# A change to a kernel

A Trainium2 kernel in raw Bass. Each change is traced through the code before it is run; then its result is given, and at the end why.

## The inputs

From the reference program:

~~~python
D_MODEL = 1024
BATCH = 1
SEQ = 1024
DEPTH = 1
GRID_W = 64
CTX_LEN = 256
MIX_W = D_MODEL
GDN_W = MIX_W // 2
GDN_DK = 128
GDN_DV = 128
GDN_HEADS = GDN_W // GDN_DV
SSM_W = MIX_W - GDN_W
SSM_HEADDIM = 64
SSM_HEADS = SSM_W // SSM_HEADDIM
SSM_GROUPS = 2
SSM_STATE = 128
SHORT_CONV = 3
CHUNK = 64
D_FF = ((8 * D_MODEL // 3 + 127) // 128) * 128
FFN_CONV = 3
EPS = 1e-6
GDN_SPLITS = (GDN_HEADS * GDN_DK, GDN_HEADS * GDN_DK, GDN_HEADS * GDN_DV, GDN_W, 2 * GDN_HEADS, 2 * GDN_HEADS)
SSM_SPLITS = (SSM_W, SSM_W, SSM_GROUPS * SSM_STATE, SSM_GROUPS * SSM_STATE, 2 * SSM_HEADS)
IN_DIM = sum(GDN_SPLITS) + sum(SSM_SPLITS)
GDN_CONV_CH = 2 * GDN_HEADS * GDN_DK + GDN_HEADS * GDN_DV
SSM_CONV_CH = SSM_W + 2 * SSM_GROUPS * SSM_STATE
D_RNN = 1024
RNN_BLOCKS = 8
RNN_BLOCK_W = D_RNN // RNN_BLOCKS
CONV_W = 4
LRU_C = 8.0
N_HEADS = 8
QK_NOPE = 128
QK_ROPE = 64
QK_DIM = QK_NOPE + QK_ROPE
V_DIM = 128
Q_LORA = 256
KV_LORA = 256
ROPE_THETA = 10000.0
Q_BLOCK = 128
def setup_inputs(seed=0):
    out = dict(first_inputs(seed))
    for name, value in second_inputs(seed + 1).items():
        if name != "x":
            out[name + "_2"] = value
    return out
def setup_inputs(seed=0):
    import zlib
    import numpy as np
    out = dict(_drawn_inputs(seed))
    spreads = {}
    factors = {'ctx': 3.374,
     'c_ctx': 3.836,
     'gdn_norm_g': 2.763,
     'ssm_conv_b': 3.003,
     'ssm_norm_g': 2.704,
     'ffn_conv_b': 3.46,
     'lru_ba_2': 64.0,
     'lru_bx_2': 38.251,
     'q_norm_g_2': 4.246,
     'kv_norm_g_2': 2.754,
     'qk_norm_q_g_2': 4.05,
     'qk_norm_k_g_2': 4.253,
     'router_bg_2': 18.594,
     'router_be_2': 15.554,
     'conv_b_2': 4.267}
    for name, (base, spread) in spreads.items():
        noise = np.random.default_rng([zlib.crc32(name.encode()), seed]).standard_normal(out[name].shape)
        drawn = base * np.exp(spread * noise) if base else spread * noise
        out[name] = jnp.asarray(drawn.astype(out[name].dtype))
    for name, factor in factors.items():
        out[name] = (out[name] * factor).astype(out[name].dtype)
    return out
~~~

## The kernel

This version passes the check below. Parts that the changes do not touch are left out, as marked.

~~~python
import numpy as np
from contextlib import ExitStack, contextmanager
import concourse.bass as bass
from concourse import mybir
from concourse.alu_op_type import AluOpType as ALU
F32 = mybir.dt.float32
I32 = mybir.dt.int32
U32 = mybir.dt.uint32
ACT = mybir.ActivationFunctionType
AX = mybir.AxisListType
P = 128
BANK = 512
D = 1024
KT = D // P
SEQ, CTX = 1024, 256
NX, NC = SEQ // P, CTX // P
# ... lines 17 to 19 left out
GH, SH, SG = 4, 8, 2
SP = 64
GW = GH * P
# ... lines 23 to 28 left out
NH, NOPE, ROPE, DV = 8, 128, 64, 128
QK = NOPE + ROPE
LORA = 256
LT = LORA // P
NG, EPG = 8, 8
NE = NG * EPG
# ... lines 35 to 64 left out
class Chain:
    def __init__(self, eng, sem, base=0):
        self.eng, self.sem, self.base, self.n = eng, sem, base, 0
    def __call__(self, instruction):
        instruction.then_inc(self.sem, 1)
        self.n += 1
        self.eng.wait_ge(self.sem, self.base + self.n)
STAGE_NUMBERS = iter(range(1 << 30))
@contextmanager
def stage(nc, *names):
    number = next(STAGE_NUMBERS)
    sems = [nc.alloc_semaphore(f"{n}_s{number}") for n in names]
# ... lines 77 to 97 left out
def front(nc, S, io, x_stage, h, high, low, pj):
    GROUP, N_W, N_U, FIRST = BANK, 3, 3, 4
    with ExitStack() as ctx, stage(
            nc, *[f"rows_in{t}" for t in range(NT)], *[f"w_in{b}" for b in range(N_W)], "silu_done", "cleared", "group_done", "group_taken",
            "selected", "squared", "rooted", "inverted", "raw_turned", "raw_taken", "raw_stored",
            "scaled", "turned", "taken", "high_done", "low_done", "small_in", "first_in", "w_high_done", "chain") as sems:
# ... lines 104 to 117 left out
        with nc.Block() as block:
            @block.sync
            def _(sp):
                for t in range(NT):
                    src = io["ctx"][t * P:(t + 1) * P, :] if t < NC else io["x"][(t - NC) * P:(t - NC + 1) * P, :]
# ... lines 123 to 210 left out
            def _(dve):
# ... lines 212 to 224 left out
                def factor(t, at, g, to):
# ... lines 226 to 247 left out
SLOTS = NT + NC
# ... lines 249 to 274 left out
        self.raw, self.high, self.low = [tile(f"first_{n}", P) for n in ("raw", "high", "low")]
def projections(nc, S, io, tri, high, low, pj):
    tiles = projection_tiles()
    MODS, M0 = 4 * KT, 2 * KT
    N, RING = len(tiles), 4
# ... lines 280 to 282 left out
    turned = [m for m, t in enumerate(tiles) if t.turns]
    stored = [m for m, t in enumerate(tiles) if t.feat is not None]
    convs = [m for m, t in enumerate(tiles) if t.conv is not None]
    with ExitStack() as ctx, stage(
# ... lines 287 to 292 left out
        chunk_done, free = sems[4:7], sems[7:10]
        (convolved, activated, squared, summed, norms_taken, rooted, turn_done, turn_free) = sems[10:18]
        feat_out, tok_out = sems[18:22], sems[22:24]
        small_turned, small_taken, gates_in, act_done, gates_done, cols_full, cols_taken, cols_exp, rows_turned, rows_taken, record_done, gates_out, zeroed, mod_in0, mod_in1, c_in, c_ready, mod_used, chain = sems[24:]
        mod_in = [mod_in0, mod_in1]
        tile = lambda n, shape: ctx.enter_context(nc.sbuf_tensor(f"pj_{n}", shape, F32))
        bank = lambda n: ctx.enter_context(nc.psum_tensor(f"pj_{n}", [P, BANK], F32))
# ... lines 300 to 315 left out
        ps = [bank(f"ps{c}") for c in range(3)]
# ... lines 317 to 326 left out
        with nc.Block() as block:
            @block.sync
            def _(sp):
# ... lines 330 to 338 left out
                def store(m):
                    t, src = tiles[m], act_t[m % RING]
# ... lines 341 to 469 left out
            def _(act):
                def taken(m, c):
                    act.wait_ge(chunk_done[c], uses_before(m, c) + 1)
                def keep_turned(m, which):
                    t = tiles[m]
                    b = count(turned, m) % 2
                    for u in which:
# ... lines 477 to 482 left out
                        if t.conv is not None and 2 * GH <= t.conv < NQKV:
                            act.wait_ge(rooted, 1)
                            for i, a in enumerate(range(a0, a1)):
                                last = nc.scalar.activation(tok[b][:, a, :], ps_t[n % 2][:, i * P:(i + 1) * P], ACT.Copy,
                                                            scale=key_norm[:, t.conv - 2 * GH, a:a + 1])
# ... lines 488 to 565 left out
            def _(dve):
# ... lines 567 to 588 left out
                def decay_columns():
                    dve.wait_ge(cols_full, 1)
                    for d in range(2):
                        part = lambda n: ps_b[d][:, n * 12 * NT:(n + 1) * 12 * NT].rearrange("p (t h) -> p t h", h=12)
                        to = lambda at: small[:, :, d, at:at + 12]
# ... lines 594 to 622 left out
                for m, t in enumerate(tiles):
                    if t.conv is not None:
# ... lines 625 to 631 left out
                        row, out = raw[:, m % 2, :], con[:, m % 2, a:W2 - 1]
# ... lines 633 to 685 left out
        self.S, self.H = tile(f"S{d}", GW), tile(f"H{d}", GW)
# ... lines 687 to 691 left out
def recurrences(nc, S, acc):
    names = DIRECTION_SEMS
    with ExitStack() as ctx, stage(nc, *[f"{n}_{d}" for d in range(2) for n in names], "chain", "zeroed",
                                *GATE_SEMS) as sems:
        sem = [DirectionSems(sems[d * len(names):(d + 1) * len(names)]) for d in range(2)]
        chain, zeroed = sems[2 * len(names):2 * len(names) + 2]
# ... lines 698 to 701 left out
        bank = [[ctx.enter_context(nc.psum_tensor(f"bk{d}{n}", [P, BANK], F32)) for n in "abcd"] for d in range(2)]
# ... lines 703 to 755 left out
        with nc.Block() as block:
# ... lines 757 to 969 left out
            def _(act):
# ... lines 971 to 1001 left out
                def gate_roots(n):
# ... lines 1003 to 1008 left out
                    nc.scalar.activation(ss_of(n, 4, 1), ss_of(n, 4, 1), ACT.Sqrt, bias=S.vec[:, e0:e0 + 1],
                                         scale=1.0 / GW).then_inc(g_rooted, 1)
# ... lines 1011 to 1314 left out
def rounded(ap):
    return ap.bitcast(mybir.dt.float32r)
# ... lines 1317 to 1320 left out
        self.high, self.x, self.low = high, x, low
# ... lines 1322 to 1330 left out
def mix_out(nc, S, io, acc, mix, h, w_first, ff_parts, xT, spare, stream, ps_ff):
    FIRST = SEQ // (2 * P)
    with ExitStack() as ctx, stage(nc, "in0", "in1", "w_in0", "w_in1", "w_high_done", "w_split", "x_weighted", "y_gated", "o_gated", "summed",
# ... lines 1334 to 1340 left out
        x_in, x_out = moved[:KT], moved[KT:]
# ... lines 1342 to 1366 left out
        with nc.Block() as block:
# ... lines 1368 to 1510 left out
            def _(act):
# ... lines 1512 to 1518 left out
                def roots(j):
# ... lines 1520 to 1523 left out
                    nc.scalar.activation(ss[:, j % 2, 4:5], ss[:, j % 2, 4:5], ACT.Sqrt, bias=S.vec[:, e0:e0 + 1],
                                         scale=1.0 / GW).then_inc(rooted, 1)
# ... lines 1526 to 1574 left out
            def _(dve):
                link = Chain(dve, chain)
                ts, tt, stt = nc.vector.tensor_scalar, nc.vector.tensor_tensor, nc.vector.scalar_tensor_tensor
                def gated(j):
# ... lines 1579 to 1656 left out
class Tables:
    def __init__(self, at, first):
        row = lambda n, i: at(f"tables_{n}", [P, SEQ], first + i * SEQ * 4)
        self.rot, self.kr, self.factor = row("rot", 0), row("kr", 1), row("factor", 2)
        self.tok = at("tables_tok", [P, 2 * NX], first + 3 * SEQ * 4)
def feed_forward(nc, S, io, parts, h, hidden, gu, xT, u, spare, stream, ps, tables, w_head, place):
    GATED, sets = 2 * FT, 4
    PARTS = [(0, 8), (8, 7), (15, 7)]
# ... lines 1665 to 1678 left out
    with ExitStack() as ctx, stage(nc, "w_in0", "w_in1", "high_taken", "w_split", "tile_done", "free0", "free1", "free2", "free3", "convolved", "activated", "zeroed", "slot_read", "hid_high", "hid_low", "x_in",
# ... lines 1680 to 1687 left out
        w_in, free = [w_in0, w_in1], [free0, free1, free2, free3]
# ... lines 1689 to 1696 left out
        both = tile("ff_gains", [P, KT])
# ... lines 1698 to 1700 left out
        rot, kr, factor, tok = tables.rot, tables.kr, tables.factor, tables.tok
        ang, k, z, ints = gu[:, 18, :], gu[:, 19, :], gu[:, 21, :], gu[:, 20, :].bitcast(I32)
        lat, sq = spare, place
# ... lines 1704 to 1707 left out
        halves = lambda ap: ap.rearrange("p (a c) -> p a c", a=2)
        lat_ps = [ps[N % sets], ps[(N + 1) % sets]]
        SPREAD, SUMS, LAT_SUMS = ps[(N + 2) % sets], ps[(N + 3) % sets][:, 0, :], ps[(N + 3) % sets][:, 1, :]
        with nc.Block() as block:
# ... lines 1712 to 1748 left out
            def _(pe):
# ... lines 1750 to 1756 left out
                for t in range(N):
                    n = weights(t)[1]
                    part = (t - GATED) // KT
                    src = h if t < GATED else hidden.part(*PARTS[part])
# ... lines 1761 to 1851 left out
            def _(act):
# ... lines 1853 to 1889 left out
                def latent(i):
# ... lines 1891 to 1893 left out
                    if i == 0:
                        to, gain = z, S.vec[:, kg:kg + 1]
                    else:
                        g = (VEC["kv_norm_g_2"][0], VEC["q_norm_g_2"][0])[(i - 1) // LT] + (i - 1) % LT
                        to, gain = lat[:, i - 1, :], S.vec[:, g:g + 1]
# ... lines 1899 to 1913 left out
            def _(dve):
# ... lines 1915 to 1946 left out
                for t in range(GATED, N):
# ... lines 1948 to 1955 left out
                    if t >= NORM:
                        wait_taken(dve, t)
                        ts(u.x[:, m, :], xT[:, m, :], both[:, m:m + 1], None, ALU.mult).then_inc(u_formed, 1)
# ... lines 1959 to 1978 left out
                tt(st[:, 2, :], st[:, 1, :], S.first_norm[:, :], ALU.mult).then_inc(scaled, 1)
                link(tt(den[:, 0, :], den[:, 0, :], den[:, 1, :], ALU.mult))
                link(ts(den[:, 0, :], den[:, 0, :], EPS, None, ALU.mult))
                dve.wait_ge(scaled, 1)
# ... lines 1983 to 1992 left out
                dve.wait_ge(spread, 1)
                nc.vector.tensor_copy(halves(factor[:, :]), SPREAD[:, :, :]).then_inc(factor_out, 1)
                dve.wait_ge(turned, 1)
# ... lines 1996 to 1999 left out
                tt(halves(kr[:, :]), SPREAD[:, :, :], halves(factor[:, :]), ALU.mult).then_inc(kr_done, 1)
# ... lines 2001 to 2008 left out
                for m in range(LT):
                    tt(halves(lat[:, m, :]), halves(lat[:, m, :]), SPREAD[:, :, :], ALU.mult)
                dve.wait_ge(q_summed, LT)
                link(stt(den[:, 2, :], SUMS[:, 2 * NX:3 * NX], 1.0 / LORA, den[:, 0, :], ALU.mult, ALU.add))
                link(stt(den[:, 2, :], SUMS[:, 3 * NX:4 * NX], 1.0 / LORA, den[:, 2, :], ALU.mult, ALU.add))
                ts(tok[:, 0:NX], den[:, 2, :], EPS, None, ALU.mult)
HEAD_UNITS = [("q", 0), ("q", 1), ("q_rope", 0), ("q_rope", 1), ("k", 0), ("k", 1), ("v", 0), ("v", 1), ("spread", 0), ("spread", 1)]
UNITS_AT = {0: (0, 1), 1: (2, 3), 2: (4, 5), 3: (6,), 4: (7,), 5: (8, 9)}
# ... lines 2017 to 2039 stand in the diff
        pT = [tile("pT_large", [P, SEQ]), tile("pT_small", [P, BANK])]
        st, norm = tile("st", [P, 2, 4]), tile("norm", [P, 2, 2 * NX])
        one, mask = tile("one", [P, P]), tile("mask", [P, P])
        sc = [bank("sc_large", 2), bank("sc_small")]
        tr, po, pj = bank("tr", 2), bank("po"), [bank(f"pj{b}") for b in range(2)]
        q_n, q_r, k_n, k_r = [lambda h, i=i: qk[:, h % 2, i, :] for i in range(4)]
        half = lambda c: slice(c * BANK, (c + 1) * BANK)
        with nc.Block() as block:
            @block.sync
            def _(sp):
                for h in range(1, NH):
                    if h >= 3:
                        sp.wait_ge(unit_done, UPH * (h - 2) + 8)
                    sp.dma_start(w[h % 2][:, :, :, :], io["w_head"][h]).then_inc(w_in[h % 2], 16)
            @block.tensor
            def _(pe):
                def head_unit(h, j):
# ... lines 2057 to 2061 left out
                    if n >= 2:
                        pe.wait_ge(free[n % 2], n // 2)
# ... lines 2064 to 2090 left out
                def scores(u):
# ... lines 2092 to 2095 left out
                    if u >= 2:
                        pe.wait_ge(exp_done, u - 1)
# ... lines 2098 to 2149 left out
            def _(act):
                def head_unit(h, j):
                    kind, c = HEAD_UNITS[j]
                    n = UPH * h + j
                    src = pj[n % 2]
                    if kind in ("q", "k"):
                        i, to, g = {"q": (0, q_n, "q_g_nope"), "k": (2, k_n, "k_g_nope")}[kind]
# ... lines 2157 to 2159 left out
                        last.then_inc(free[n % 2], 1)
                        if c == 1:
                            act.wait_ge(free[n % 2], n // 2 + 1)
                            act.sem_inc(squared, 1)
                    elif kind == "q_rope":
                        act.wait_ge(unit_done, n + 1)
                        nc.scalar.activation(sq[0:ROPE, 1, half(c)], src[0:ROPE, :], ACT.Square).then_inc(rope_squared, 1)
                        if c == 1:
                            act.wait_ge(rope_squared, 2 * (h + 1))
                            act.sem_inc(squared, 1)
# ... lines 2170 to 2172 left out
                def exponential(u):
                    h, b = units[u]
                    n = (b + 1) * P
                    act.wait_ge(max_done, u + 1)
                    if u >= 2:
                        act.wait_ge(turned, u - 1)
                    nc.scalar.activation(p[u % 2][:, 0:n], sc[u % 2][:, 0:n], ACT.Exp, bias=st[:, u % 2, 1:2],
                                         scale=norm[:, h % 2, b:b + 1], accum_out=st[:, u % 2, 2:3]).then_inc(exp_done, 1)
# ... lines 2181 to 2185 left out
                for u in range(U):
# ... lines 2187 to 2189 left out
                    for j in UNITS_AT.get(u % NX, ()) if h + 1 < NH else ():
                        head_unit(h + 1, j)
                    if u % NX == 4 and h + 1 < NH:
                        root(h + 1)
                    n = (b + 1) * P
                    act.wait_ge(turned, u + 1)
                    if u >= 2:
                        act.wait_ge(pv_done, u - 1)
# ... lines 2198 to 2212 stand in the diff
            def _(dve):
                link = Chain(dve, chain)
                ts, tt, stt = nc.vector.tensor_scalar, nc.vector.tensor_tensor, nc.vector.scalar_tensor_tensor
                nc.vector.tensor_copy(rounded(one[:, :]), S.ident)
                nc.vector.tensor_copy(rounded(mask[:, :]), S.mat[:, MAT["neg1"], :]).then_inc(mask_ready, 1)
                def head_unit(h, j):
                    kind, c = HEAD_UNITS[j]
                    n = UPH * h + j
                    src, done = pj[n % 2], free[n % 2]
                    if kind == "q_rope":
                        g0 = VEC["q_g_rot"][0]
                        dve.wait_ge(rope_squared, 2 * h + c + 1)
                        stt(q_r(h)[:, half(c)], src[:, :], S.vec[:, g0:g0 + 1], rot[:, half(c)], ALU.mult, ALU.mult).then_inc(done, 1)
                    elif kind == "v":
                        dve.wait_ge(unit_done, n + 1)
                        nc.vector.tensor_copy(v[h % 2][:, 4 * c:4 * c + 4, :].rearrange("p t c -> p (t c)"), src[:, :]).then_inc(done, 1)
                    elif kind == "spread":
# ... lines 2230 to 2235 left out
                        if c == 1:
                            dve.wait_ge(done, n // 2 + 1)
                            dve.sem_inc(head_ready, 1)
# ... lines 2239 to 2241 left out
                def inverse(h):
# ... lines 2243 to 2245 left out
                    dve.sem_inc(inverted, 1)
                def maximum(u):
# ... lines 2248 to 2250 left out
                    stt(st[:, u % 2, 1:2], st[:, u % 2, 0:1], -1.0, norm[:, h % 2, b:b + 1], ALU.mult, ALU.mult).then_inc(max_done, 1)
# ... lines 2252 to 2257 left out
                for u in range(U + 1):
                    if u < U:
                        h, b = units[u]
                        n = (b + 1) * P
                        dve.wait_ge(exp_done, u + 1)
                        link(nc.vector.reciprocal(st[:, u % 2, 3:4], st[:, u % 2, 2:3]))
                        nc.vector.tensor_scalar(p[u % 2][:, 0:n], p[u % 2][:, 0:n], st[:, u % 2, 3:4], None, ALU.mult).then_inc(probs_done, 1)
                    if u + 1 < U:
                        maximum(u + 1)
                    if u % NX == 4 and u < U and h + 1 < NH:
                        take_sums(h + 1)
                    if u >= 1:
                        w_h, w_b = units[u - 1]
                        dve.wait_ge(pv_done, u)
                        nc.vector.tensor_copy(oT[:, w_h, w_b * P:(w_b + 1) * P], po[:, 0:P]).then_inc(o_copied, 1)
                    if u < U and h + 1 < NH:
                        for j in UNITS_AT.get(u % NX, ()):
# ... lines 2275 to 2281 stand in the diff
    LAST_GATE = R + 2 * KT - 2
    def weights(t):
        if t < X:
            m, view = t // 2, (w_in2[:, :, IN2_GB:IN2_GB + D], feature_tiles(io["w_mla_o_2"]))[t % 2]
        elif t < Y:
            m, view = t - X, w_in2[:, :, IN2_X:IN2_X + D]
        elif t < R:
            m, view = t - Y, w_in2[:, :, IN2_Y:IN2_Y + D]
        elif t < W:
            m, view = (t - R) // 2, (w_in2[:, :, IN2_GA:IN2_GA + D], feature_tiles(io["w_rnn_o_2"]))[t % 2]
# ... lines 2292 to 2294 left out
    def source(t):
        if t >= W:
            return merged_parts
        if t < X and t % 2:
            return o
        return xr_parts if R <= t and t % 2 else u
    with ExitStack() as ctx, stage(nc, "w_in0", "w_in1", "high_taken", "w_split", "tile_done", "free0", "free1", "o_high_done", "o_low_done",
# ... lines 2302 to 2311 stand in the diff
        raw = [spare[:, 1 + b, :].rearrange("p (k c) -> p k c", c=P) for b in range(2)]
# ... lines 2313 to 2319 stand in the diff
        row = [spare[:, 0, :], spare[:, 3, :]]
        squares, acc_sq = [temps[:, KT - 2 + b, :] for b in range(2)], xr[:, KT - 2, :]
        logits = ps_lru[:, 1, :].rearrange("p (n c) -> p n c", c=P)[:, :, 0:NG + NE]
        token_sums = ps_lru[:, 1, NG + NE:NG + NE + NX]
        w_lru = [ap.rearrange("p (n j) -> p n j", j=P) for ap in row]
        halves = lambda ap: ap.rearrange("p (a c) -> p a c", a=2)
        whole = lambda ap: ap.rearrange("p a c -> p (a c)")
# ... lines 2327 to 2330 left out
        with nc.Block() as block:
            @block.sync
            def _(sp):
                for t in range(N):
# ... lines 2335 to 2337 left out
                    if t == 2:
                        sp.dma_start(gw[:, :, :], io["router_w"].rearrange("(k p) m -> p k m", p=P)).then_inc(router_in, 16)
# ... lines 2340 to 2343 left out
                    if t == W:
                        sp.wait_ge(tile_done, LAST_GATE + 1)
                        sp.dma_start(xT[:, :, :], stream).then_inc(x_in, 16)
                    if t == W + 1:
                        sp.wait_ge(tile_done, W)
                        sp.dma_start(first_experts[0][:, :], io["exp_w"][0:P, :]).then_inc(expert_in, 16)
                        sp.dma_start(routing[:, :], io["routing"]).then_inc(expert_in, 16)
                    if t == W + 3:
                        sp.dma_start(first_experts[1][:, :], io["exp_w"][STATIC * P:(STATIC + 1) * P, :]).then_inc(expert_in, 16)
                sp.wait_ge(expert_in, 48)
            @block.gpsimd
            def _(pool):
                def collect(m):
                    pool.wait_ge(x_squared, m + 1)
                    if m >= 2:
                        pool.wait_ge(collected, m - 1)
                    nc.gpsimd.tensor_tensor(acc_sq, acc_sq, squares[m % 2], ALU.add).then_inc(collected, 1)
                for t in range(N):
                    high, low = parts[t % 2]
                    pool.wait_ge(w_in[t % 2], 16 * (t // 2 + 1))
                    if t >= 2:
                        pool.wait_ge(tile_done, t - 1)
                    nc.gpsimd.tensor_copy(rounded(high[:, :, :]), raw[t % 2][:, :, :]).then_inc(high_taken, 1)
                    pool.wait_ge(high_taken, t + 1)
                    nc.gpsimd.tensor_tensor(rounded(low[:, :, :]), raw[t % 2][:, :, :], high[:, :, :], ALU.subtract).then_inc(w_split, 1)
# ... lines 2369 to 2372 left out
            def _(pe):
# ... lines 2374 to 2402 left out
                for t in range(N):
                    if t == W - 1:
# ... lines 2405 to 2408 left out
                        last.then_inc(spread, 1)
# ... lines 2410 to 2425 left out
                    else:
                        for c in range(2):
# ... lines 2428 to 2430 left out
                            if c == 0:
                                last.then_inc(half_done, 1)
                                router_row(KT - 2)
                    last.then_inc(tile_done, 1)
# ... lines 2435 to 2438 left out
                for c in range(2):
                    tiles = range(c * NX // 2, (c + 1) * NX // 2)
                    pe.wait_ge(x_done, KT + c)
                    router(KT - 1, tiles)
                    pe.wait_ge(x_squared, KT + c)
                    last = sums(squares[(KT - 1) % 2], tiles)
                last.then_inc(router_done, 1)
            @block.scalar
            def _(act):
                def unit(n):
# ... lines 2449 to 2452 left out
                    nc.scalar.activation(r(b), ps_lru[:, 0, :], ACT.Sigmoid, bias=S.vec[:, ba + n:ba + n + 1])
                    nc.scalar.activation(g(b), ps_lru[:, 1, :], ACT.Sigmoid, bias=S.vec[:, bx + n:bx + n + 1]).then_inc(sig_done, 1)
                    if n == 0:
                        act.wait_ge(lam_done, 1)
                    act.wait_ge(sig_done, n + 1)
                    nc.scalar.activation(a(b), r(b), ACT.Exp, scale=fac[:, 0, n:n + 1])
                    nc.scalar.activation(e2(b), r(b), ACT.Exp, scale=fac[:, 1, n:n + 1])
                    nc.scalar.activation(r(b), r(b), ACT.Tanh, scale=fac[:, 2, n:n + 1]).then_inc(exps_done, 1)
# ... lines 2461 to 2483 stand in the diff
                    gelu(m)
                    if m >= 1:
# ... lines 2486 to 2494 stand in the diff
                    nc.scalar.activation(rounded(merged_parts.high[:, m, :]), merged[:, m, :], ACT.Copy).then_inc(m_high_done, 1)
                for m in range(KT - 1):
                    act.wait_ge(x_done, m + 1)
                    if m >= 3:
                        act.wait_ge(collected, m - 2)
                    nc.scalar.activation(acc_sq if m == 0 else squares[m % 2], xT[:, m, :], ACT.Square).then_inc(x_squared, 1)
                act.wait_ge(collected, KT - 3)
                for c in range(2):
                    at = slice(c * BANK, (c + 1) * BANK)
                    act.wait_ge(x_done, KT + c)
                    nc.scalar.activation(squares[(KT - 1) % 2][:, at], xT[:, KT - 1, at], ACT.Square).then_inc(x_squared, 1)
                nc.scalar.activation(flat("e")[:, 0:1], S.ones[:, 0:1], ACT.Sqrt)
            @block.vector
# ... lines 2508 to 2517 stand in the diff
                        if j < CONV_W - 1:
                            link(last)
                    last.then_inc(free[m % 2], 1)
                def unit(n):
                    b = n % 2
# ... lines 2523 to 2525 left out
                    link(tt(g(b), g(b), xr[:, n, :], ALU.mult))
                    dve.wait_ge(rooted, n + 1)
                    link(tt(g(b), g(b), e2(b), ALU.mult))
                    nc.vector.tensor_tensor_scan(xr[:, n, :], a(b), g(b), 0.0, ALU.mult, ALU.add).then_inc(scanned, 1)
                link(ts(flat("m"), lam, -1.0, 0.0, ALU.mult, ALU.max))
                stt(flat("e"), flat("m"), -2.0, lam, ALU.mult, ALU.subtract).then_inc(lam_ready, 1)
                dve.wait_ge(lam_exp, 1)
                log1p_series(nc, link, flat)
                link(stt(flat("m"), flat("z2"), 2.0, flat("m"), ALU.mult, ALU.add))
                for j, c in enumerate((-8.0, -16.0, 8.0)):
                    last = ts(fac[:, j, :], flat("m"), c, None, ALU.mult)
                last.then_inc(lam_done, 1)
                g0 = VEC["norm2_g_2"][0]
# ... lines 2539 to 2546 stand in the diff
                    convolve(n)
                    if n >= 1:
# ... lines 2549 to 2555 stand in the diff
                        dve.wait_ge(xr_high_done, m)
                        tt(rounded(xr_parts.low[:, m - 1, :]), xr[:, m - 1, :], xr_parts.high[:, m - 1, :], ALU.subtract).then_inc(xr_low_done, 1)
                dve.wait_ge(xr_high_done, KT)
                tt(rounded(xr_parts.low[:, KT - 1, :]), xr[:, KT - 1, :], xr_parts.high[:, KT - 1, :], ALU.subtract).then_inc(xr_low_done, 1)
                def merged_low(m):
# ... lines 2561 to 2567 stand in the diff
                    dve.wait_ge(tile_done, R + 2 * m + 2)
                    tt(halves(row[0]), halves(row[0]), ps[1][:, :, :], ALU.mult).then_inc(free[1], 1)
                    wait_taken(dve, R + 2 * m + 1)
                    tt(merged[:, m, :], merged[:, m, :], row[0], ALU.add).then_inc(merged_done, 1)
                merged_low(KT - 1)
                dve.wait_ge(x_in, 16)
                dve.wait_ge(spread, 1)
                fg = VEC["final_norm_g"][0]
                for m in range(KT):
                    link(stt(xT[:, m, :], xT[:, m, :], S.vec[:, fg + m:fg + m + 1], ps_lru[:, 0, :], ALU.mult, ALU.mult))
                    if m == KT - 1:
                        for c in range(2):
                            at = slice(c * BANK, (c + 1) * BANK)
                            if c == 0:
                                dve.wait_ge(half_done, 1)
                            else:
                                dve.wait_ge(tile_done, N)
                            tt(xT[:, m, at], xT[:, m, at], ps[m % 2][:, c, :], ALU.add).then_inc(x_done, 1)
                        break
                    dve.wait_ge(tile_done, W + m + 1)
                    link(tt(halves(xT[:, m, :]), halves(xT[:, m, :]), ps[m % 2][:, :, :], ALU.add))
                    dve.sem_inc(free[m % 2], 1)
                    dve.sem_inc(x_done, 1)
                dve.wait_ge(router_done, 1)
                nc.vector.tensor_copy(spare[:, 0, 0:NX * (NG + NE)].rearrange("p (n c) -> p n c", c=NG + NE), logits)
                ts(spare[:, 0, NX * (NG + NE):NX * (NG + NE + 1)], token_sums, 1.0 / D, EPS, ALU.mult, ALU.add)
# ... lines 2594 to 2607 left out
def experts(nc, S, io, xT, spare, w, routing, offset):
# ... lines 2609 to 2616 left out
    with ExitStack() as ctx, stage(
            nc, *[f"w13_in{n}" for n in range(6)], *[f"w2_in{n}" for n in range(6)], *[f"late_in{n}" for n in range(3)],
            *[f"x_in{n}" for n in range(3)], "y_out0", "y_out1", *[f"h_stored{t}" for t in range(NX)],
            *[f"tile_in{t}" for t in range(NX)], "turned", "rooted", "inverted", "scaled", "h_ready", "diff_ready", "exp_done", "counted", "chain", "hot_ready", "blocks_ready", "marks_ready", "spots_ready",
            "root_split", "shares_ready", "shares_done", "share_ready", "rounded_ready", "u_chain", "placed", "chosen", "ranked", "table_done", "tok_found", "tok_spread", "tok_ready", "table_ready", "over_ready", "over_done", "over_share_ready", "over_found", "over_spread", "over_tok_ready", "weights_ready", "x_taken",
            "xT_ready", "h_done", "s_ready", "g_ready", "g_turned", "gT_ready", "y_done", "y_ready", "added", "out_stored") as sems:
        w13_in, w2_in, late_in, x_in, y_out = sems[0:6], sems[6:12], sems[12:15], sems[15:18], sems[18:20]
        h_stored, tile_in = sems[20:28], sems[28:36]
        (turned, rooted, inverted, scaled, h_ready, diff_ready, exp_done, counted, chain, hot_ready, blocks_ready, marks_ready, spots_ready,
         root_split, shares_ready, shares_done, share_ready, rounded_ready, u_chain, placed, chosen, ranked, table_done, tok_found, tok_spread, tok_ready, table_ready, over_ready, over_done, over_share_ready, over_found, over_spread, over_tok_ready, weights_ready, x_taken,
         xT_ready, h_done, s_ready, g_ready, g_turned, gT_ready, y_done, y_ready, added, out_stored) = sems[36:]
        at = lambda n, shape, where, dt=F32: nc.alloc_sbuf_tensor_at(f"mo_{n}", shape, dt, offset=where)
        low, middle, top_place = offset["oT"] + UNIT * 4, offset["uT"] + 2 * UNIT * 4, offset["o_high"] + UNIT * 4
# ... lines 2630 to 2661 left out
        spread, starts = tile("spread", [P, NX, NG, EPG]), tile("starts", [P, NE])
        rank, whole, past, first, high = [tile(n, [P, 2 * NX]) for n in ("rank", "whole", "past", "first", "high")]
# ... lines 2664 to 2679 left out
        both, pair_hot = rt("both", [P, NX, E]), rt("pair_hot", [P, NX, J])
# ... lines 2681 to 2701 left out
        with nc.Block() as block:
# ... lines 2703 to 2751 left out
                nc.gpsimd.tensor_copy(rounded(under_tri[:, :]), S.mat[:, MAT["before"], :]).then_inc(rounded_ready, 1)
# ... lines 2753 to 2934 left out
            def _(dve):
# ... lines 2936 to 3038 left out
                def overflow_rows():
# ... lines 3040 to 3044 left out
                    dve.sem_inc(table_ready, 1)
# ... lines 3046 to 3052 left out
                dve.wait_ge(exp_done, 1)
# ... lines 3054 to 3073 left out
                    link(stt(h_back(t), y_back(t)[:, 0:D], gates[:, t:t + 1], h_back(t), ALU.mult, ALU.add))
                    stt(h_back(t), y_back(t)[:, D:2 * D], gates[:, NX + t:NX + t + 1], h_back(t), ALU.mult, ALU.add).then_inc(added, 1)
def build_program(nc, io):
    with ExitStack() as ctx:
        dram = lambda n, shape: nc.dram_tensor(n, shape, F32, kind="Internal").ap()
# ... lines 3079 to 3084 stand in the diff
        S.xT_dram = dram("xT_scratch", (P, KT, SEQ))
        S.z_dram = dram("z_scratch", (P, 2 * GH, SEQ))
        S.feat_dram = dram("feat_scratch", (P, N_FEAT, SLOTS * P))
        S.tok_dram = dram("tok_scratch", (P, N_TOK, SLOTS * P))
        S.small_dram = dram("small_scratch", (P, SLOTS, 2, NSMALL))
        S.rows_dram = dram("rows_scratch", (24, SLOTS * P))
        S.xn_dram = dram("xn_scratch", (SEQ, D))
        S.h_dram = dram("h_scratch", (SEQ, D))
        S.y_dram = dram("y_scratch", (2 * SEQ, D))
        S.ident, S.ones = S.mat[:, MAT["ident"], :], S.mat[:, MAT["ones"], :]
        vec = lambda n, k=0: S.vec[:, VEC[n][0] + k:VEC[n][0] + k + 1]
        with ExitStack() as first:
# ... lines 3097 to 3099 left out
            at = nc.sbuf_base - 2 * KT * T * 4
            high = nc.alloc_sbuf_tensor_at("h_high", [P, KT, T], F32, offset=at)
            low = nc.alloc_sbuf_tensor_at("h_low", [P, KT, T], F32, offset=at + KT * T * 4)
# ... lines 3103 to 3106 left out
        stream = S.xT_dram
        bytes_of = lambda kt: kt * SEQ * 4
        offset = {}
# ... lines 3110 to 3114 left out
        def source(n, high, x, place, kt=KT):
            at = lambda part, where, kt: nc.alloc_sbuf_tensor_at(f"{n}_{part}", [P, kt, SEQ], F32, offset=offset[where])
            return Source(at("high", high, KT), x, at("low", place, kt))
# ... lines 3118 to 3120 left out
        xT, spare = acc[:, 0:KT, :], acc[:, KT:SLOTS, :]
        with features("ffn_high"), ExitStack() as banks:
            place = nc.alloc_sbuf_tensor_at("ff_parts", [P, 4, KT, P], F32, offset=offset["ffn_high"] + bytes_of(KT + FT))
            ff_parts = [(place[:, 2 * b, :, :], place[:, 2 * b + 1, :, :]) for b in range(2)]
            h = source("ffn_in", "ffn_high", xT, "stream")
            ps_ff = [banks.enter_context(nc.psum_tensor(f"ps_ff{b}", [P, 2, BANK], F32)) for b in range(4)]
            with features("mixT"):
                mix = source("mix", "ffn_high", None, "mixT")
                mix_out(nc, S, io, acc, mix, h, ff_parts, ff_parts, xT, spare, stream, ps_ff)
            with features("guT", FT) as guT, nc.sbuf_tensor("ff_parts_place", [P, 4, KT, P], F32):
                at = lambda n, shape, where: nc.alloc_sbuf_tensor_at(n, shape, F32, offset=where)
                uT = at("uT_features", [P, KT, SEQ], offset["guT"])
                u = source("u", "stream", uT, "guT")
                tables = Tables(at, offset["guT"] + bytes_of(KT))
                w_head = at("first_head", [P, LT, 4, P], offset["ffn_high"] + bytes_of(5))
                feed_forward(nc, S, io, ff_parts, h, source("hidden", "ffn_high", guT, "guT", FT), guT, xT, u, spare, stream, ps_ff,
                             tables, w_head, at("ff_place", [P, KT, SEQ], offset["ffn_high"]))
        with features("oT") as oT, features("uT"):
            at = lambda n, where: nc.alloc_sbuf_tensor_at(n, [P, UNIT], F32, offset=where)
# ... lines 3140 to 3152 stand in the diff
        experts(nc, S, io, xT, spare, [[w[2 * q], w[2 * q + 1]] for q in range(3)], routing, offset)
def _columns(a):
    return a.reshape(-1, P).T
def _constants():
    i, j = np.arange(P)[:, None], np.arange(P)[None, :]
# ... lines 3158 to 3176 left out
def _layout(a):
# ... lines 3178 to 3191 left out
    for n, to in (("qk_norm_q_g_2", "q_g"), ("qk_norm_k_g_2", "k_g")):
# ... lines 3193 to 3202 left out
    row = {n: f(n).reshape(-1) for n in ("gdn_dt_bias", "ssm_dt_bias", "gdn_A_log", "ssm_A_log", "ssm_D")}
# ... lines 3204 to 3239 left out
def kernel(**inputs):
# ... lines 3241 to 3244 left out
    io = {n[3:-5]: nc.dram_tensor(n, v.shape, mybir.dt.from_np(v.dtype), kind="ExternalInput").ap()
          for n, v in arrays.items()}
    io["out"] = nc.dram_tensor("out_0_dram", (SEQ, D), F32, kind="ExternalOutput").ap()
# ... lines 3248 to 3250 left out
~~~

## The check

Each version is built for the chip and then run in the instruction-level simulator with its race detector on. The run must end, and the outputs must be finite and agree with the reference within bounds. A version can fail by a data race, a semaphore race, a deadlock, NaN or inf, wrong values, a read of memory that it has not written, or a refusal by the build. The simulator fills memory that was never written with NaN and refuses most reads of bytes that still belong to an earlier tile. The race detector takes semaphore waits and drains, with what follows from them, as order. Queue order serves between TensorE's matmuls and transposes, except in the row-tile case below; on another engine it does not order a compute instruction's write after an earlier compute instruction's read, whatever the distance. It also counts as data races, when nothing orders them, two engines on one PSUM bank and 32-partition quadrant, reads included; two matmuls from different row tiles of one tiling mode into one bank and quadrant; and two Pool instructions in which different Q7 cores both read or both write the same 16 partitions, the cores being counted from each operand's start partition. A wait on an engine's compute instruction covers its earlier compute instructions. Most reads of SBUF or PSUM bytes last written under another tensor's name are refused, padding included.

## Change 1, to the kernel above

~~~diff
--- before.py
+++ after.py
@@ -2017,23 +2017,22 @@
 SUMS_AT = {2: ((5, 0, 0),), 3: ((6, 0, 4), (-6, 2, 0)), 4: ((7, 2, 4),)}
 SPREAD = HEAD_UNITS.index(("spread", 0))
 BLOCK_ORDER = [7, 0, 6, 1, 5, 2, 4, 3]
-def mla_heads(nc, S, io, lat, u, tables, qk, oT, w_head):
+def mla_heads(nc, S, io, lat, tables, qk, oT, w_head):
     scale, UPH = float(QK) ** -0.5, len(HEAD_UNITS)
     units = [(h, b) for h in range(NH) for b in BLOCK_ORDER]
     rot, kr, tok = tables.rot, tables.kr, tables.tok
     U = len(units)
     with ExitStack() as ctx, stage(
             nc, "w_in0", "w_in1", "unit_done", "free0", "free1", "rope_squared", "squared", "joined", "summed", "sums_taken", "rooted", "inverted", "head_ready", "scores_done",
-            "max_done", "exp_done", "probs_done", "turned", "turned_out", "pv_done", "o_copied", "mask_ready", "u_chain", "chain") as sems:
+            "max_done", "exp_done", "probs_done", "turned", "turned_out", "pv_done", "o_copied", "mask_ready", "chain") as sems:
         w_in, free = sems[0:2], sems[3:5]
         unit_done = sems[2]
         (rope_squared, squared, joined, summed, sums_taken, rooted, inverted, head_ready, scores_done, max_done, exp_done, probs_done, turned, turned_out,
-         pv_done, o_copied, mask_ready, u_chain, chain) = sems[5:]
+         pv_done, o_copied, mask_ready, chain) = sems[5:]
         tile = lambda n, shape: ctx.enter_context(nc.sbuf_tensor(f"mh_{n}", shape, F32))
         bank = lambda n, banks=1: ctx.enter_context(nc.psum_tensor(f"mh_{n}", [P, banks * BANK], F32))
         w = [tile(f"w{b}", [P, LT, 4, P]) for b in range(2)]
         weights_of = lambda h: w_head if h == 0 else w[h % 2]
-        whole = oT[:, NH - 1, :]
         v = [tile(f"v{b}", [P, NX, DV]) for b in range(2)]
         sq = tile("sq", [P, 3, SEQ])
         p = [tile("p_large", [P, SEQ]), tile("p_small", [P, BANK])]
@@ -2198,15 +2197,7 @@
                     nc.scalar.activation(pT[u % 2][:, 0:n], tr[:, 0:n], ACT.Copy).then_inc(turned_out, 1)
             @block.gpsimd
             def _(pool):
-                link = Chain(pool, u_chain)
-                def scale_u(k):
-                    link(nc.gpsimd.tensor_tensor(whole, u.high[:, k, :], u.low[:, k, :], ALU.add))
-                    link(nc.gpsimd.tensor_tensor(whole, whole, tables.factor[:, :], ALU.mult))
-                    link(nc.gpsimd.tensor_copy(rounded(u.high[:, k, :]), whole))
-                    link(nc.gpsimd.tensor_tensor(rounded(u.low[:, k, :]), whole, u.high[:, k, :], ALU.subtract))
                 for h in range(NH):
-                    for k in (range(2) if h == 1 else range(h, h + 1) if h else ()):
-                        scale_u(k)
                     pool.wait_ge(squared, 3 * h + 2)
                     nc.gpsimd.tensor_tensor(sq[0:ROPE, 0, :], sq[0:ROPE, 0, :], sq[0:ROPE, 1, :], ALU.add).then_inc(joined, 1)
             @block.vector
@@ -2275,7 +2266,7 @@
                             head_unit(h + 1, j)
                         if u % NX == 4:
                             inverse(h + 1)
-def branch(nc, S, io, u, o, merged, merged_parts, xr, xr_parts, temps, xT, spare, stream, first_experts, routing):
+def branch(nc, S, io, u, o, merged, merged_parts, xr, xr_parts, temps, xT, spare, stream, first_experts, routing, tables, gw):
     w_in2 = feature_tiles(io["w_in_2"])
     G, X, Y, R, W = 0, 2 * KT, 3 * KT, 4 * KT, 6 * KT
     N = 7 * KT
@@ -2302,10 +2293,10 @@
                                    "lru_loaded", "lam_ready", "lam_exp", "lam_done", "gates_full",
                                    "sig_done", "exps_done", "mult_ready", "rooted", "scanned", "multiplied", "xr_high_done",
                                    "xr_low_done", "merged_done", "m_high_done", "m_low_done", "x_in", "spread", "router_in", "gw_ready",
-                                   "x_done", "x_squared", "collected", "router_done", "expert_in", "half_done", "chain") as (
+                                   "x_done", "x_squared", "collected", "router_done", "expert_in", "half_done", "factor_in", "scaled", "gated", "chain") as (
             w_in0, w_in1, high_taken, w_split, tile_done, free0, free1, o_high_done, o_low_done, lru_loaded,
             lam_ready, lam_exp, lam_done, gates_full, sig_done, exps_done, mult_ready, rooted, scanned, multiplied, xr_high_done,
-            xr_low_done, merged_done, m_high_done, m_low_done, x_in, spread, router_in, gw_ready, x_done, x_squared, collected, router_done, expert_in, half_done, chain):
+            xr_low_done, merged_done, m_high_done, m_low_done, x_in, spread, router_in, gw_ready, x_done, x_squared, collected, router_done, expert_in, half_done, factor_in, scaled, gated, chain):
         w_in, free = [w_in0, w_in1], [free0, free1]
         wait_taken = lambda eng, t: eng.wait_ge(free[t % 2], t // 2 + 1)
         tile = lambda n, shape: ctx.enter_context(nc.sbuf_tensor(n, shape, F32))
@@ -2313,7 +2304,7 @@
         parts = [(tile(f"w_br_high{b}", [P, KT, P]), tile(f"w_br_low{b}", [P, KT, P])) for b in range(2)]
         lam_t = {n: tile(f"lam_{n}", [P, KT]) for n in ("e", "m", "q", "z", "z2", "p")}
         fac = tile("lam_fac", [P, 3, KT])
-        gw = tile("router_gw", [P, KT, NG + NE])
+        factor = tile("row_factor", [P, SEQ])
         ps = [ctx.enter_context(nc.psum_tensor(f"ps_br{b}", [P, 2, BANK], F32)) for b in range(2)]
         ps_lru = ctx.enter_context(nc.psum_tensor("ps_lru", [P, 2, 2 * BANK], F32))
         r, g, a, e2 = [lambda b, i=i: temps[:, 4 * b + i, :] for i in range(4)]
@@ -2461,23 +2452,20 @@
                     act.wait_ge(mult_ready, n + 1)
                     nc.scalar.activation(e2(b), e2(b), ACT.Sqrt).then_inc(rooted, 1)
                 def gelu(m):
-                    act.wait_ge(tile_done, Y + m + 1)
-                    if m >= 2:
-                        act.wait_ge(multiplied, m - 1)
-                    nc.scalar.activation(halves(row[m % 2]), ps[m % 2][:, :, :], ACT.Gelu_apprx_tanh).then_inc(free[m % 2], 1)
+                    act.wait_ge(scaled, KT + m + 1)
+                    nc.scalar.activation(row[m % 2], row[m % 2], ACT.Gelu_apprx_tanh).then_inc(gated, 1)
                 def xr_high(m):
                     act.wait_ge(multiplied, m + 1)
                     nc.scalar.activation(rounded(xr_parts.high[:, m, :]), xr[:, m, :], ACT.Copy).then_inc(xr_high_done, 1)
-                def sigmoid(t):
-                    act.wait_ge(tile_done, t + 1)
-                    nc.scalar.activation(halves(row[0]), ps[0][:, :, :], ACT.Sigmoid).then_inc(free[0], 1)
+                def sigmoid(n):
+                    act.wait_ge(scaled, n + 1)
+                    nc.scalar.activation(row[0], row[0], ACT.Sigmoid).then_inc(gated, 1)
+                nc.scalar.activation(factor[:, :], tables.factor[:, :], ACT.Copy).then_inc(factor_in, 1)
                 act.wait_ge(lam_ready, 1)
                 nc.scalar.activation(flat("e"), flat("e"), ACT.Exp).then_inc(lam_exp, 1)
                 high_parts(nc, act, o, o_high_done)
                 for m in range(KT):
-                    if m >= 1:
-                        wait_taken(act, G + 2 * m - 1)
-                    sigmoid(G + 2 * m)
+                    sigmoid(m)
                 for n in range(KT):
                     unit(n)
                 for m in range(KT):
@@ -2486,9 +2474,7 @@
                         xr_high(m - 1)
                 xr_high(KT - 1)
                 for m in range(KT):
-                    if m >= 1:
-                        act.wait_ge(merged_done, m)
-                    sigmoid(R + 2 * m)
+                    sigmoid(2 * KT + m)
                 act.wait_ge(tile_done, LAST_GATE + 1)
                 for m in range(KT):
                     act.wait_ge(merged_done, m + 1)
@@ -2508,10 +2494,15 @@
             def _(dve):
                 tt, stt, ts = nc.vector.tensor_tensor, nc.vector.scalar_tensor_tensor, nc.vector.tensor_scalar
                 link = Chain(dve, chain)
+                def scale(t, to):
+                    dve.wait_ge(tile_done, t + 1)
+                    tt(halves(to), ps[t % 2][:, :, :], halves(factor[:, :]), ALU.mult).then_inc(scaled, 1)
+                    dve.sem_inc(free[t % 2], 1)
                 def convolve(m):
                     dve.wait_ge(tile_done, X + m + 1)
                     tap = lambda j: S.vec[:, cw + j * KT + m:cw + j * KT + m + 1]
                     out, src = xr[:, m, :], whole(ps[m % 2][:, :, :])
+                    link(tt(src, src, factor[:, :], ALU.mult))
                     link(ts(out, src, tap(CONV_W - 1), S.vec[:, cb + m:cb + m + 1], ALU.mult, ALU.add))
                     for j in range(1, CONV_W):
                         last = stt(out[:, j:SEQ], src[:, 0:SEQ - j], tap(CONV_W - 1 - j), out[:, j:SEQ], ALU.mult, ALU.add)
@@ -2539,8 +2530,10 @@
                 dve.wait_ge(router_in, 16)
                 tt(gw[:, :, :], gw[:, :, :], over(S.vec[:, g0:g0 + KT], [P, KT, NG + NE]), ALU.mult).then_inc(gw_ready, 1)
                 low_parts(nc, dve, o, o_high_done, o_low_done)
+                dve.wait_ge(factor_in, 1)
                 for m in range(KT):
-                    wait_taken(dve, G + 2 * m)
+                    scale(G + 2 * m, row[0])
+                    dve.wait_ge(gated, m + 1)
                     dve.wait_ge(tile_done, G + 2 * m + 2)
                     tt(halves(merged[:, m, :]), halves(row[0]), ps[1][:, :, :], ALU.mult).then_inc(free[1], 1)
                 for n in range(KT):
@@ -2549,7 +2542,8 @@
                         unit(n - 1)
                 unit(KT - 1)
                 for m in range(KT):
-                    wait_taken(dve, Y + m)
+                    scale(Y + m, row[m % 2])
+                    dve.wait_ge(gated, KT + m + 1)
                     dve.wait_ge(scanned, m + 1)
                     tt(xr[:, m, :], xr[:, m, :], row[m % 2], ALU.mult).then_inc(multiplied, 1)
                     if m >= 1:
@@ -2561,7 +2555,8 @@
                     dve.wait_ge(m_high_done, m + 1)
                     tt(rounded(merged_parts.low[:, m, :]), merged[:, m, :], merged_parts.high[:, m, :], ALU.subtract).then_inc(m_low_done, 1)
                 for m in range(KT):
-                    wait_taken(dve, R + 2 * m)
+                    scale(R + 2 * m, row[0])
+                    dve.wait_ge(gated, 2 * KT + m + 1)
                     if m == KT - 1:
                         for n in range(KT - 1):
                             merged_low(n)
@@ -3079,6 +3074,7 @@
         tile = lambda n, shape, dt=F32: ctx.enter_context(nc.sbuf_tensor(n, shape, dt))
         S = Shared()
         S.mat, S.vec, S.row = tile("mat", [P, NMAT, P]), tile("vec", [P, NVEC]), tile("row", [P, NROW])
+        lvl_at = nc.sbuf_base
         S.lvl = tile("lvl", [P, 2 * LEVELS + 1, SP])
         S.mod, S.fac, S.first_norm = tile("mod", [P, 2, 48]), tile("fac", [P, 3, KT]), tile("first_norm", [P, NX])
         S.query_eps = S.mod[:, 1, 2 * KT:6 * KT].rearrange("p (t h) -> p t h", h=GH)
@@ -3140,13 +3136,14 @@
             w = {0: at("mo_w00", offset["oT"])}
             with nc.sbuf_tensor("tables_place", [P, 3 * SEQ + 2 * NX], F32):
                 with nc.sbuf_tensor("qk", [P, 2, 4, SEQ], F32) as qk:
-                    mla_heads(nc, S, io, spare, u, tables, qk, oT, w_head)
+                    mla_heads(nc, S, io, spare, tables, qk, oT, w_head)
             with features("merged") as merged:
                 with features("o_high") as temps:
                     w[1] = at("mo_w01", offset["o_high"])
                     routing = nc.alloc_sbuf_tensor_at("routing", [P, NROUTING], F32, offset=ROUTING_AT)
+                    gw = nc.alloc_sbuf_tensor_at("router_gw", [P, KT, NG + NE], F32, offset=lvl_at)
                     branch(nc, S, io, u, source("o", "o_high", oT, "oT"), merged, source("merged", "uT", merged, "merged"), oT,
-                           source("xr", "o_high", oT, "oT"), temps, xT, spare, stream, [w[0], w[1]], routing)
+                           source("xr", "o_high", oT, "oT"), temps, xT, spare, stream, [w[0], w[1]], routing, tables, gw)
         for n in range(2):
             w[2 + n] = at(f"mo_w1{n}", offset["uT"] + n * UNIT * 4)
             w[4 + n] = at(f"mo_w2{n}", offset["stream"] + n * UNIT * 4)
~~~

### Trace

1. The diff, in order.
- `mla_heads` loses the parameter `u`, the semaphore `u_chain`, the alias `whole` on `oT` row 7, and the Pool work `scale_u`, which multiplied `u.high`/`u.low` by `tables.factor`.
- `branch` gains `tables` and `gw`, the semaphores `factor_in`, `scaled`, `gated`, and an SBUF tile `row_factor` [P, SEQ]. Its own `gw` tile goes.
- ScalarE: `gelu` and `sigmoid` now work in place on `row[...]`, wait on `scaled` and increment `gated`. A Copy fills `factor`. The waits on `multiplied`, on `wait_taken(act, G + 2 * m - 1)` and on `merged_done` before a sigmoid are removed.
- VectorE: a new `scale(t, to)` moves PSUM times `factor` into `row`. `convolve` gains a multiply in PSUM. The loops G, Y and R call `scale` and wait on `gated`.
- `build_program`: `lvl_at` is recorded, `gw` is placed over `S.lvl`, and the calls change.

2. Is every product of `u` scaled once? `source(t)` returns `u` for even t below X, for X..Y-1, for Y..R-1, and for even t from R to W-1. With KT = 8, G = 0, X = 16, Y = 24, R = 32, W = 48. The G loop scales 0, 2, ..., 14. `convolve(m)` scales 16 to 23 before the taps and bias. The Y loop scales 24 to 31, and the R loop 32, 34, ..., 46. The factor depends on the token alone, so it commutes with the contraction. The algebra holds.

3. Does `tables.factor` survive until the Copy? `Tables` puts it at `offset["guT"] + bytes_of(KT)` plus two rows. In `branch`, the place held by `tables_place` is given back and `merged` is entered, so its rows probably cover it. The first printed write to `merged` is in the G loop, after `dve.wait_ge(factor_in, 1)`. The Copy reads under the name `tables_factor`, which `feed_forward` wrote. The later writes by `low_parts` and `high_parts` go to `oT` and `o_high`. No printed line overwrites it first.

4. `gw` over `S.lvl`: it needs KT * (NG + NE) * 4 = 8 * 72 * 4 = 2304 bytes per partition. `S.lvl` has (2 * LEVELS + 1) * 64 * 4 bytes; LEVELS is not printed. Six levels would give 3328. The DMA at `t == 2` writes all of `gw` under its own name before VectorE reads it behind `router_in`. Whether some later stage reads `S.lvl` is in unprinted lines; the recurrences end earlier.

5. Operands of the new instructions. `scale` has one PSUM input and one SBUF input, fp32, with output in SBUF. The new `convolve` line `tt(src, src, factor[:, :], ALU.mult)` reads PSUM once and writes fp32 PSUM, which VectorE may do. It sits inside `link`, so the taps read finished data, and `last.then_inc(free[m % 2], 1)` frees the bank later. Legal.

6. Counts. `scaled` reaches 8 after G, 16 after Y, 24 after R. `sigmoid(m)` waits m + 1, `gelu(m)` waits 9 + m, `sigmoid(2 * KT + m)` waits 17 + m. `gated` follows in the same order: VectorE waits m + 1, 9 + m, 17 + m. First trip: `scaled` 1, sigmoid, `gated` 1. Last: 24 and 24. `free[0]` gets one increment per `scale` of an even tile, as the former activation gave. No cycle appears.

7. How does `scale` release the bank? Its lines are `tt(halves(to), ps[t % 2][:, :, :], halves(factor[:, :]), ALU.mult).then_inc(scaled, 1)` and then `dve.sem_inc(free[t % 2], 1)`. Nothing between them waits on `scaled`. The Trainium skill's PSUM page says that an increment on a sequencer instruction waits only for the dispatch of earlier engine instructions and is no completion signal. At G with m = 0, `free[0]` can become 1 while VectorE still reads `ps[0]`. TensorE's tile 2 into `ps[0]` needs only `free[0]` at 1 plus its weights. In the final xT loop, the comparable `dve.sem_inc(free[m % 2], 1)` stands behind a `link`, which waits for completion. Here a TensorE write and a VectorE read of the same banks are left unordered. The wait `dve.wait_ge(gated, m + 1)` comes after the increment and does not help.

8. What of `row[0]` in the G loop? Trip 0: `scale` writes it, ScalarE rewrites it in place, then VectorE's `tt(halves(merged[:, m, :]), halves(row[0]), ps[1][:, :, :], ALU.mult).then_inc(free[1], 1)` reads it. Trip 1: `scale(G + 2, row[0])` writes it. Before that VectorE waits `tile_done` at 3. Does that cover the read in trip 0? Tile 2 lies in `ps[0]` and waits for `free[0]` at 1; tile 1 needs no `free[1]`. Neither implies `free[1]` at 1. The old code had ScalarE wait for exactly that before overwriting `row[0]`. Under the stated check, VectorE queue order does not order a write after an earlier read. A middle trip, m = 4, is alike: `tile_done` at 9 implies `free[0]` at 4 and, through tile 7, `free[1]` at 3, while the read of trip 3 gives 4. Unordered on every such trip.

9. The Y loop for `row[m % 2]`: in trip m, `multiplied` reaches m + 1. In trip m + 1, VectorE waits `xr_high_done` at m + 1, which ScalarE gives only after `multiplied` at m + 1. So the write in trip m + 2 is covered, though the direct wait on `multiplied` is gone.

10. The R loop: the add `tt(merged[:, m, :], merged[:, m, :], row[0], ALU.add).then_inc(merged_done, 1)` reads `row[0]`, and the next `scale(R + 2 * m + 2, row[0])` overwrites it. The `merged_done` wait formerly held by ScalarE is removed, and `tile_done` cannot depend on that add. For m = 0, `wait_taken(dve, R + 1)` precedes the add and covers only the earlier multiply. A second write after read without a wait.

11. Weighing. The algebra, counts, operands and lifetime of the factor come out right, so wrong values or a hang are unlikely. Steps 7, 8 and 10 each leave accesses to the same bytes unordered, and steps 7 and 8 are already present around the first two trips of the G loop. The forecast is that the race detector reports a data race early in `branch`, on `ps[0]` or on `row[0]`.

Verdict before the run: it fails with a data race (chance of passing: 4 in 100).

### Result

The version failed with a data race.

~~~text
PsumBankConflict: PSUM bank conflict (core 0): PE WRITE(ps_br0) and the earlier DVE READ(ps_br0) both use PSUM bank 0, partitions 0-31, and nothing orders them: the earlier instruction is DVE instruction #1895 and engine PE is only synchronized with DVE instructions through #1894.
Prior Instruction I-23922 : DVE TensorTensor wait:S[tile_done_s7]>=1 out=[dt.float32@acc_set+8192:[[12288, 128], [1, 1024]]] in=[dt.float32@ps_br0_set:[[1024, 128], [1, 1024]], dt.float32@row_factor_set:[[1024, 128], [1, 1024]]] op=AluOpType.mult  update:S[scaled_s7]++1
Current Instruction I-20806 :  PE Matmult wait:S[free0_s7]>=1 out=[dt.float32@ps_br0_set:[[1024, 128], [1, 512]]] in=[dt.float32r@u_high_11830_set:[[8192, 128], [1, 512]], dt.float32r@w_br_high0_set:[[1024, 128], [1, 128]]] start_tensor_calc=True stop_tensor_calc=False tile_size=(128, 128) tile_position=(0, 0) 
~~~

## Trying a fix

Step 7 found it: PE's `free0_s7` >= 1 is met by `dve.sem_inc(free[t % 2], 1)` while DVE #1895 may still read `ps_br0`; synchronization reaches only #1894. The increment needs completion before it. Steps 8 and 10 name the `row[0]` overwrites, which need `free[1]` and `merged_done` waits.

~~~diff
--- before.py
+++ after.py
@@ -2497,5 +2497,6 @@
                 def scale(t, to):
                     dve.wait_ge(tile_done, t + 1)
-                    tt(halves(to), ps[t % 2][:, :, :], halves(factor[:, :]), ALU.mult).then_inc(scaled, 1)
+                    link(tt(halves(to), ps[t % 2][:, :, :], halves(factor[:, :]), ALU.mult))
+                    dve.sem_inc(scaled, 1)
                     dve.sem_inc(free[t % 2], 1)
                 def convolve(m):
@@ -2533,4 +2534,6 @@
                 dve.wait_ge(factor_in, 1)
                 for m in range(KT):
+                    if m >= 1:
+                        wait_taken(dve, G + 2 * m - 1)
                     scale(G + 2 * m, row[0])
                     dve.wait_ge(gated, m + 1)
@@ -2556,4 +2559,6 @@
                     tt(rounded(merged_parts.low[:, m, :]), merged[:, m, :], merged_parts.high[:, m, :], ALU.subtract).then_inc(m_low_done, 1)
                 for m in range(KT):
+                    if m >= 1:
+                        dve.wait_ge(merged_done, m)
                     scale(R + 2 * m, row[0])
                     dve.wait_ge(gated, 2 * KT + m + 1)
~~~

`link` waits for the multiply before either increment, so TensorE and ScalarE both start after it. The two added waits name instructions already issued on VectorE, with counts m for tile 2m - 1 and for the add of trip m - 1, so no cycle arises; `scaled` still ends at 24. The remaining risk is `router_gw` over `S.lvl`: `ROUTING_AT` and later readers are not printed, and an overlap there could surface. A pass is more likely than not. Chance of passing: 83 in 100.

The patched version passed the check.

The pass confirms that the patched version leaves no unordered access that the check finds, and that `router_gw` over `S.lvl` raises no fault there; the patched version was not run on a chip. The patch cures the fault and keeps the change. The two `row[0]` waits were tested only together with `link`, so neither is proven necessary by a run.

## Why change 1 failed

The rule is on the Trainium skill's PSUM page: an increment on a sequencer instruction follows the dispatch of earlier engine instructions, not their completion. Before the change, `.then_inc(free[0], 1)` and `.then_inc(free[m % 2], 1)` stood on the activations that read these banks.

A chip can be harmed: the same page says that a TensorE write and a VectorE read on one bank and quadrant at the same time raise `PSUM_COLLISION` and may return wrong data.

The trace in hindsight. The forecast was right, and step 7 decided it. Step 3's "probably cover it" and step 4's "Six levels" rest on left-out lines; the patched version's pass shows that neither placement faults in the simulator, but not that the rows overlap or that `LEVELS` is six.

The message did not name the faults of steps 8 and 10, and no run showed them alone, so they stay likely. The patched version orders both overwrites: `wait_taken(dve, G + 2 * m - 1)` in the G loop and `dve.wait_ge(merged_done, m)` in the R loop.

To carry over. When a bank's release moves from `.then_inc` on the reading instruction to a separate `sem_inc`, check that a wait for that read's completion or an explicit drain stands between them. When a scratch write moves to the engine that reads it, check that each removed cross-engine wait is replaced or still follows from other waits, as in step 9.
